# A change to a kernel

A Trainium2 kernel in Tile. Each change is traced through the code before it is run; then its result is given, and at the end why.

## The inputs

From the reference program:

~~~python
D_MODEL = 2048
BATCH = 1
SEQ = 512
DEPTH = 1
HEAD_DIM = 64
D_MIX = D_MODEL
N_MIXERS = 4
GROUP_WIDTH = D_MIX // N_MIXERS
N_HEADS_GROUP = GROUP_WIDTH // HEAD_DIM
DILATED_PATTERNS = ((128, 1), (512, 4), (2048, 16))
DIL_BLOCK = 128
SGU_CHUNK = 128
SGU_LN_EPS = 1e-5
MOBA_BLOCK = 256
MOBA_TOPK = 3
MOBA_Q_CHUNK = 16
RWKV_W_LORA = 96
RWKV_A_LORA = 96
RWKV_G_LORA = 256
RWKV_LN_EPS = 64e-5
RWKV_WIDTH = 3 * GROUP_WIDTH + RWKV_W_LORA + RWKV_A_LORA + RWKV_G_LORA
RWKV_SPLITS = (GROUP_WIDTH, GROUP_WIDTH + RWKV_W_LORA, 2 * GROUP_WIDTH + RWKV_W_LORA,
               3 * GROUP_WIDTH + RWKV_W_LORA, 3 * GROUP_WIDTH + RWKV_W_LORA + RWKV_A_LORA)
NUM_BUCKETS = 32
MAX_DISTANCE = 2048
D_FF = -(-8 * D_MODEL // (3 * 256)) * 256
QKV_WIDTH = 3 * GROUP_WIDTH
SGU_WIDTH = 2 * GROUP_WIDTH
IN_SPLITS = (QKV_WIDTH, QKV_WIDTH + SGU_WIDTH, 2 * QKV_WIDTH + SGU_WIDTH)
D_IN_PROJ = 2 * QKV_WIDTH + SGU_WIDTH + RWKV_WIDTH
NORM_EPS = 1e-6
NEG_INF = -1e30
~~~

The reference program's inputs, by name, type and shape:

~~~text
x: float32 [1, 512, 2048]
norm_mix_g: float32 [1, 2048]
w_in: float32 [1, 2048, 6080]
pos_bias: float32 [32, 16]
sgu_ln_g: float32 [1, 512]
sgu_w: float32 [1, 8, 128, 128]
sgu_b: float32 [1, 8, 128]
rwkv_mu: float32 [1, 1984]
rwkv_w0: float32 [1, 512]
rwkv_w2: float32 [1, 96, 512]
rwkv_a0: float32 [1, 512]
rwkv_a2: float32 [1, 96, 512]
rwkv_g2: float32 [1, 256, 512]
rwkv_k_k: float32 [1, 512]
rwkv_k_a: float32 [1, 512]
rwkv_r_k: float32 [1, 8, 64]
rwkv_lnx_g: float32 [1, 512]
rwkv_lnx_b: float32 [1, 512]
branch_norm_g: float32 [1, 2048]
w_out: float32 [1, 2048, 2048]
norm_ffn_g: float32 [1, 2048]
w_gate: float32 [1, 2048, 5632]
w_up: float32 [1, 2048, 5632]
w_down: float32 [1, 5632, 2048]
norm_final_g: float32 [2048]
~~~

## The kernel

This version passes the check below.

~~~python
import itertools
from contextlib import ExitStack
import concourse.bass as bass
import concourse.tile as tile
from concourse import mybir
from concourse._compat import with_exitstack
F32 = mybir.dt.float32
F32R = mybir.dt.float32r
AF = mybir.ActivationFunctionType
OP = mybir.AluOpType
PSUM = bass.MemoryType.PSUM
S = 512
D = 2048
KT = 16
H = 8
NG = 44
FG = 8
C = 64
NCH = S // C
NORM_EPS = 1e-6
LN_EPS = 64e-5
SGU_EPS = 1e-5
EXPH = 0.6065306597126334
TW = 640
BLK_D, BLK_B, BLK_C, BLK_A = 0, 16, 24, 36
V_NMG, V_NFG, V_FIN, V_BRG, V_MU = 0, 16, 32, 48, 64
V_W0, V_A0, V_KK, V_KA, V_RK, V_SB = 80, 84, 88, 92, 96, 100
NV = 108
M_ID, M_RA, M_16, M_LVL, M_BLK = 0, 128, 256, 320, 448
NM = 450
@with_exitstack
def hybrid_kernel(ctx, tc, xT, wi, wt, wo, wgu, wdn, vec, rows, sgw, w2a2, g2, pbias, cmask, oneh, addc, out):
    nc = tc.nc
    pe, dv, ac, gp = nc.tensor, nc.vector, nc.scalar, nc.gpsimd
    cpool = ctx.enter_context(tc.tile_pool(name="cpool", bufs=1))
    wp = ctx.enter_context(tc.tile_pool(name="wp", bufs=1))
    p2 = ctx.enter_context(tc.tile_pool(name="p2", bufs=79))
    p1 = ctx.enter_context(tc.tile_pool(name="p1", bufs=8))
    ps = ctx.enter_context(tc.tile_pool(name="ps", bufs=1, space=PSUM))
    dpool = ctx.enter_context(tc.tile_pool(name="dpool", bufs=1, space=bass.MemoryType.DRAM))
    ctx.enter_context(tc.manual_schedule())
    def t2(name, shape=(128, 512), dt=F32):
        return p2.tile(list(shape), dt, name=name, tag="s2")
    def th(name, shape=(128, 4, C)):
        return p1.tile(list(shape), F32, name=name, tag="sh", bufs=14)
    def t1(name, shape=(128, 8), dt=F32):
        return p1.tile(list(shape), dt, name=name, tag="s1")
    def pm(name):
        return ps.tile([128, 512], F32, name=name, tag="pm", bufs=4)
    def px(name):
        return ps.tile([128, 512], F32, name=name, tag="px", bufs=4)
    chunks = []
    tok_group = 0
    for g in range(16):
        for kq in range(4):
            chunks.append(wi[g, kq])
        for _ in range({7: 2, 11: 1, 15: 1}.get(g, 0)):
            for kq in range(8):
                chunks.append(wt[tok_group, kq])
            tok_group += 1
    for g in range(8):
        for br in (3, 1, 2):
            chunks.append(wo[g, br])
    for g in range(8):
        chunks.append(wo[g, 0])
    ffg = []
    b = 0
    while b < NG:
        n = min(FG, NG - b)
        ffg.append((b, n))
        b += n
    for b0, n in ffg:
        for b in range(b0, b0 + n):
            for kq in range(4):
                chunks.append(wgu[b, kq])
        for dp in range(8):
            for kq in range(n // 4):
                chunks.append(wdn[dp, b0 // 4 + kq])
    raws, parts = {}, {}
    st = dict(dma=0, split=0, use=0)
    PF, SP = 3, 2
    def issue_dma():
        i = st["dma"]
        if i >= len(chunks):
            return
        st["dma"] += 1
        raws[i] = wp.tile([128, 4, 256], F32, name="wraw", bufs=3)
        nc.sync.dma_start(raws[i].rearrange("p k n -> p (k n)"), chunks[i].rearrange("p k n -> p (k n)"))
    def issue_split():
        i = st["split"]
        if i >= len(chunks):
            return
        st["split"] += 1
        r = raws.pop(i)
        if i >= len(chunks) - 8:
            hi, lo = ([t2(n, (128, 2, 256), F32R) for _ in range(2)] for n in ("whi", "wlo"))
            for u in range(2):
                ac.activation(hi[u], r[:, 2 * u:2 * u + 2], AF.Copy)
                dv.tensor_sub(lo[u], r[:, 2 * u:2 * u + 2], hi[u].bitcast(F32))
            parts[i] = (hi, lo)
            return
        hi = wp.tile([128, 4, 256], F32R, name="whi", tag="wsp", bufs=4)
        lo = wp.tile([128, 4, 256], F32R, name="wlo", tag="wsp", bufs=4)
        ac.activation(hi, r, AF.Copy)
        dv.tensor_sub(lo, r, hi.bitcast(F32))
        parts[i] = (hi, lo)
    def dma_first(k):
        if k == 0:
            raws[0] = wp.tile([128, 4, 256], F32, name="wraw", bufs=3)
            st["dma"] = 1
        nc.sync.dma_start(raws[0][:, k], chunks[0][:, k])
    def split_first(k):
        if k == 0:
            parts[0] = tuple(wp.tile([128, 4, 256], F32R, name=n, tag="wsp", bufs=4) for n in ("whi", "wlo"))
            st["split"] = 1
        hi, lo = parts[0]
        ac.activation(hi[:, k], raws[0][:, k], AF.Copy)
        dv.tensor_sub(lo[:, k], raws[0][:, k], hi[:, k].bitcast(F32))
    def next_chunk():
        i = st["use"]
        st["use"] += 1
        ahead = 2 if i + SP >= len(chunks) - 8 else 0
        while st["dma"] <= min(i + PF + ahead, len(chunks) - 1):
            issue_dma()
        while st["split"] <= min(i + SP - 1 + ahead, len(chunks) - 1):
            issue_split()
        return parts.pop(i)
    def gemm(nchunk, rhs, on_block):
        acc = [None, None]
        for c in range(nchunk):
            hi, lo = next_chunk()
            for b in range(2):
                if c == 0:
                    acc[b] = pm(f"acc{b}")
                for k in range(4):
                    xh, xl = rhs(c, k)
                    wh = hi[:, k, b * 128:(b + 1) * 128]
                    wl = lo[:, k, b * 128:(b + 1) * 128]
                    pe.matmul(acc[b], wh, xh, start=(c == 0 and k == 0), stop=False)
                    pe.matmul(acc[b], wh, xl, start=False, stop=False)
                    pe.matmul(acc[b], wl, xh, start=False, stop=(c == nchunk - 1 and k == 3))
                if c == nchunk - 1:
                    on_block(b, acc[b])
                yield
    def gemm_tok(on_tok):
        acc = [None] * 4
        for c in range(8):
            hi, lo = (x.rearrange("p (k u) n -> p k (u n)", k=2) for x in next_chunk())
            for i in range(4):
                if c == 0:
                    acc[i] = pm(f"acc{i % 2}")
                ic = slice(i * 128, (i + 1) * 128)
                for k in range(2):
                    th_, tl = xh[2 * c + k][:, ic], xl[2 * c + k][:, ic]
                    pe.matmul(acc[i], th_, hi[:, k], start=(c == 0 and k == 0), stop=False)
                    pe.matmul(acc[i], th_, lo[:, k], start=False, stop=False)
                    pe.matmul(acc[i], tl, hi[:, k], start=False, stop=(c == 7 and k == 1))
                if c == 7:
                    on_tok(i, acc[i])
                if i % 2:
                    yield
    xr = []
    xh, xl = [], []
    vc = cpool.tile([128, NV], F32, name="vc")
    cm = cpool.tile([128, NM], F32, name="cm")
    R1 = cpool.tile([128, 512], F32, name="R1")
    eps = cpool.tile([128, 3], F32, name="eps")
    ones = cpool.tile([128, 1], F32, name="ones")
    for e, v in enumerate((NORM_EPS, SGU_EPS, LN_EPS)):
        gp.memset(eps[:, e:e + 1], v)
    ac.activation(R1[:, 0:1], eps[:, 0:1], AF.Copy)
    nc.scalar.dma_start(vc, vec)
    gp.memset(ones, 1.0)
    for j in range(KT):
        t = t2("xraw")
        xr.append(t)
        nc.sync.dma_start(t, xT[:, j, :])
        if j < 4:
            dma_first(j)
        elif j in (7, 11):
            issue_dma()
    nc.sync.dma_start(cm, cmask)
    ident = cm[:, M_ID:M_ID + 128]
    blk2 = cm[:, M_BLK:M_BLK + 2]
    mRA = cm[:, M_RA:M_RA + 128]
    def half4(col):
        return cm[:, None, col:col + C].to_broadcast([128, 4, C])
    def vcol(i):
        return vc[:, i:i + 1]
    class RowNorm:
        def __init__(self, blocks=range(4), n=D):
            self.blocks, self.n = blocks, n
        def add(self, sq):
            self.acc = px("pacc")
            for i in self.blocks:
                pe.matmul(self.acc[:, i:i + 1], sq[:, i * 128:(i + 1) * 128], ones, start=True, stop=True)
        def root(self):
            r = self.r = t1("rn", (128, 4))
            cc = slice(self.blocks[0], self.blocks[-1] + 1)
            ac.activation(r[:, cc], self.acc[:, cc], AF.Sqrt, scale=1.0 / self.n, bias=eps[:, 0:1])
            dv.reciprocal(r[:, cc], r[:, cc])
        def spread(self):
            p = px("pR")
            for i in self.blocks:
                pe.transpose(p[:, i * 128:(i + 1) * 128], self.r[:, i:i + 1].to_broadcast([128, 128]), ident)
            return p
    norm1 = RowNorm()
    def split_x(j):
        h_, l_ = t2("xhi", dt=F32R), t2("xlo", dt=F32R)
        xh.append(h_)
        xl.append(l_)
        g = vcol(V_NMG + j)
        ac.activation(h_, xr[j], AF.Copy, scale=g)
        if j < 4:
            split_first(j)
        dv.scalar_tensor_tensor(l_, xr[j], g, h_.bitcast(F32), op0=OP.mult, op1=OP.subtract)
    for j in range(8):
        split_x(j)
    def rhs_x(c, k):
        kt = 4 * c + k
        return xh[kt], xl[kt]
    tdram = dpool.tile([16, TW], F32, name="tdram")
    def tables():
        pb = t1("pb", (32, 16))
        oh = [t2("oh", (32, TW // 2)) for _ in range(2)]
        ad = [t2("ad", (16, TW // 2)) for _ in range(2)]
        nc.sync.dma_start(pb, pbias)
        for u in range(2):
            cc = slice(u * TW // 2, (u + 1) * TW // 2)
            nc.sync.dma_start(oh[u], oneh[:, cc])
            nc.sync.dma_start(ad[u], addc[:, cc])
        for _ in range(8):
            yield
        for u in range(2):
            p = px("pt")
            pe.matmul(p[:16, :TW // 2], pb, oh[u], start=True, stop=True)
            dv.tensor_add(ad[u], p[:16, :TW // 2], ad[u])
            nc.sync.dma_start(tdram[:, u * TW // 2:(u + 1) * TW // 2], ad[u])
            yield
    class RW:
        pass
    rw = RW()
    rw.ready = {}
    rw.wait = []
    def d_block(j, acc):
        p = t2("pblk")
        if rw.wait is not None:
            ac.activation(p, acc, AF.Copy)
            rw.wait.append(lambda: d_shift(j, p, p))
        else:
            d_shift(j, p, acc)
    def d_shift(j, p, acc):
        d = t2("pd")
        dv.tensor_mul(p, acc, R1)
        ac.activation(d[:, 0:1], p[:, 0:1], AF.Copy, scale=-1.0)
        dv.tensor_sub(d[:, 1:], p[:, 0:511], p[:, 1:])
        if j in (0, 1):
            o = t2("wdad")
        elif j in (2, 3):
            if j == 2:
                rw.gd = []
            o = t2("gd")
            rw.gd.append(o)
        else:
            kind, half = ((1, 0), (0, 0), (1, 1), (0, 1), (2, 0), (2, 1))[(j - 4) // 2]
            o = t2("rkv")
            later = ((kind, 2 * half + j % 2), o)
        dv.scalar_tensor_tensor(o, d, vcol(V_MU + j), p, op0=OP.mult, op1=OP.add)
        if j < 4:
            rw.ready["blk", j] = o
        else:
            rw.ready[later[0]] = o
    def rwkv_pre():
        w2t = [t2("w2a2", (96, 512)) for _ in range(2)]
        for u in range(2):
            nc.sync.dma_start(w2t[u], w2a2[:, u])
        while ("blk", 1) not in rw.ready:
            yield
        yield
        wad = [t2("th"), rw.ready["blk", 1]]
        ac.activation(wad[0][:96], rw.ready["blk", 0][:96], AF.Tanh)
        yield
        smask = t2("smask")
        gp.memset(smask, 1.0)
        gp.memset(smask.rearrange("p (c t) -> p c t", t=C)[:, :, 0:1], 0.0)
        rw.pend = t1("pend", (128, 4, NCH))
        rw.RA, rw.BK, rw.q = [None] * 4, [None] * 4, [None] * 4
        rw.cs, rw.a, rw.P, rw.PI, rw.rn = [], [], [], [], [None] * 4
        yield
        for hp in range(4):
            pw, pa = px("pw"), px("pa")
            for u, p in ((0, pw), (1, pa)):
                pe.matmul(p, w2t[u][:, hp * 128:(hp + 1) * 128], wad[u][:96], start=True, stop=True)
            sg, a = t2("sg"), t2("a")
            ac.activation(sg, pw, AF.Sigmoid, bias=vcol(V_W0 + hp))
            ac.activation(a, pa, AF.Sigmoid, bias=vcol(V_A0 + hp))
            cs = t2("cs")
            dv.tensor_tensor_scan(cs, smask, sg, 0.0, op0=OP.mult, op1=OP.add)
            dv.tensor_scalar(a, a, -1.0, None, op0=OP.add)
            rw.cs.append(cs)
            rw.a.append(a)
            yield
        while ("blk", 3) not in rw.ready:
            yield
        for u in range(2):
            ac.activation(rw.gd[u], rw.gd[u], AF.Sigmoid)
        yield
        for hp in range(4):
            cs3 = rw.cs[hp].rearrange("p (c t) -> p c t", t=C)
            P, PI = t2("P"), t2("PI")
            ac.activation(P, rw.cs[hp], AF.Exp, scale=-EXPH)
            ac.activation(rw.pend[:, hp, :], cs3[:, :, C - 1], AF.Exp, scale=-EXPH)
            ac.activation(PI, rw.cs[hp], AF.Exp, scale=EXPH)
            rw.P.append(P)
            rw.PI.append(PI)
            yield
        del rw.cs
        for half in range(2):
            hps = (2 * half, 2 * half + 1)
            while (1, hps[1]) not in rw.ready:
                yield
            sq = {}
            for hp in hps:
                sq[hp] = t2("sqk")
                ac.activation(sq[hp], rw.ready[1, hp], AF.Square, scale=vcol(V_KK + hp))
            yield
            yield
            p = px("pss")
            for hp in hps:
                for i in range(4):
                    o = 4 * (hp % 2) + i
                    pe.matmul(p[:, 2 * o:2 * o + 2], sq[hp][:, i * 128:(i + 1) * 128], blk2, start=True, stop=True)
            rn = t1("rnk", (128, 2, 4, 2))
            dv.tensor_scalar(rn, p[:, 0:16].rearrange("p (a i e) -> p a i e", a=2, i=4), 1e-24, None, op0=OP.max)
            ac.activation(rn, rn, AF.Sqrt)
            dv.reciprocal(rn, rn)
            for hp in hps:
                rw.rn[hp] = rn[:, hp % 2]
            yield
            live = [pre_pair(hp) for hp in hps]
            while live:
                g = live.pop(0)
                if next(g, "end") != "end":
                    live.append(g)
                    yield
        side.append(rwkv_chain())
        side.append(rwkv_inv())
        yield
        while (2, 3) not in rw.ready:
            yield
        yield
        for i in range(4):
            vt = t2("vt")
            p = px("pvt")
            for hp in range(4):
                pe.transpose(p[:, hp * 128:(hp + 1) * 128], rw.ready[2, hp][:, i * 128:(i + 1) * 128], ident)
            ac.activation(vt, p, AF.Copy)
            rw.vt.append(vt)
            yield
        rw.ready.clear()
    rw.vt = []
    def pre_pair(hp):
        kkr, rb = t2("kkr"), t2("rb", (128, 4, 2, C))
        k = rw.ready.pop((1, hp))
        ac.activation(kkr, k, AF.Copy, scale=vcol(V_KK + hp))
        ac.activation(rb, rw.rn[hp][:, :, :, None].to_broadcast([128, 4, 2, C]), AF.Copy)
        p = px("prk")
        for i in range(4):
            pe.transpose(p[:, i * 128:(i + 1) * 128], rb[:, i].rearrange("p e t -> p (e t)"), ident)
        dv.tensor_mul(kkr, kkr, p)
        yield
        P3 = rw.P[hp].rearrange("p (c t) -> p c t", t=C)
        PI3 = rw.PI[hp].rearrange("p (c t) -> p c t", t=C)
        a = rw.a[hp]
        RA = [t2("RA", (128, 4, 2, C)) for _ in range(2)]
        BK = [t2("BK", (128, 4, 2, C)) for _ in range(2)]
        kk3 = kkr.rearrange("p (c t) -> p c t", t=C)
        for q in range(2):
            cc = slice(4 * q, 4 * q + 4)
            ac.activation(RA[q][:, :, 1, 0:1], kk3[:, cc, 0:1], AF.Copy, scale=-1.0)
            dv.scalar_tensor_tensor(RA[q][:, :, 1, 1:], kk3[:, cc, 1:], -1.0, P3[:, cc, 0:C - 1], op0=OP.mult, op1=OP.mult)
        yield
        kp = t2("kp")
        dv.tensor_scalar(kp, a, vcol(V_KA + hp), None, op0=OP.mult)
        dv.scalar_tensor_tensor(kp, kp, 1.0, k, op0=OP.add, op1=OP.mult)
        yield
        dv.scalar_tensor_tensor(kkr, a, 1.0, kkr, op0=OP.add, op1=OP.mult)
        for q in range(2):
            cc = slice(4 * q, 4 * q + 4)
            dv.tensor_mul(BK[q][:, :, 0, :], kk3[:, cc], PI3[:, cc])
        yield
        kp3 = kp.rearrange("p (c t) -> p c t", t=C)
        for q in range(2):
            cc = slice(4 * q, 4 * q + 4)
            dv.tensor_mul(BK[q][:, :, 1, :], kp3[:, cc], PI3[:, cc])
        yield
        while (0, hp) not in rw.ready:
            yield
        r = rw.ready.pop((0, hp))
        r3 = r.rearrange("p (c t) -> p c t", t=C)
        for q in range(2):
            cc = slice(4 * q, 4 * q + 4)
            dv.tensor_mul(RA[q][:, :, 0, :], r3[:, cc], P3[:, cc])
        rw.RA[hp], rw.BK[hp] = RA, BK
        yield
        dv.scalar_tensor_tensor(kp, r, vcol(V_RK + hp), kp, op0=OP.mult, op1=OP.mult)
        yield
        yield
        p = px("pbon")
        for i in range(4):
            pe.matmul(p[:, i * 2:i * 2 + 2], kp[:, i * 128:(i + 1) * 128], blk2, start=True, stop=True)
        if hp == 0:
            rw.bon = t1("bon", (128, 4, 8))
        dv.tensor_copy(rw.bon[:, :, 2 * hp:2 * hp + 2], p[:, 0:8].rearrange("p (i h) -> p i h", h=2))
        yield
    rw.inv = {}
    rw.done = 0
    def turned(name, w):
        p = px("pxx")
        t = th(name)
        for hp in range(4):
            pe.transpose(p[0:64, hp * 128:(hp + 1) * 128], w[:, hp, :], ident)
        for e in range(2):
            ac.activation(t[64 * e:64 * e + 64], p[0:64].rearrange("p (h e v) -> p h e v", h=4, e=2)[:, :, e, :], AF.Copy)
        return t
    def each_head(name, w, m):
        p = px(name)
        p3 = p[:, 0:256].rearrange("p (h v) -> p h v", h=4)
        for h in range(H):
            o = slice(64 * (h % 2), 64 * (h % 2) + 64)
            pe.matmul(p3[o, h // 2, :], w[o, h // 2, :], m[o, h // 2, :], start=True, stop=True)
        return p3
    NB = 16
    def m16():
        m = cm[:, M_16:M_16 + 64].rearrange("p (b t) -> p b t", t=NB)
        return m[:, None].to_broadcast([128, 4, 4, NB])
    def blocks4(t):
        return t.rearrange("p h (b t) -> p h b t", t=NB)
    def scratch(t, ci, n):
        return bass.AP(tensor=t.tensor, offset=t.offset + ci * 8 * NB * NB, ap=[[NB, 128], [32 * NB * NB, 4 * n], [1, NB]])
    def rwkv_inv():
        for q4 in range(2):
            dL = dpool.tile([128, NB * NB], F32, name="dL", tag="dL", bufs=2)
            dX = dpool.tile([2, 128, NB * NB], F32, name="dX", tag="dX", bufs=2)
            got = []
            for ci in range(4):
                c = 4 * q4 + ci
                while c > rw.done + 3:
                    yield
                gm = [t2("gm", (128, 4, 2, C)) for _ in range(2)]
                for q in range(2):
                    p = px("pg")
                    p3 = p.rearrange("p (h a) -> p h a", h=4)
                    for u in range(4):
                        h = 2 * u + q
                        rr = slice(64 * q, 64 * q + 64)
                        pe.matmul(p3[:, u, :], rw.BK[h // 2][q4][rr, ci].rearrange("p a t -> p (a t)"),
                                  rw.RA[h // 2][q4][rr, ci].rearrange("p a t -> p (a t)"), start=True, stop=True)
                    dv.tensor_mul(gm[q].rearrange("p h a t -> p h (a t)"), p3,
                                  mRA[:, None, :].to_broadcast([128, 4, 128]))
                yield
                LT, Lm, Ld = th("LT"), th("Lm"), p1.tile([128, 4, NB], F32, name="Ld", bufs=2)
                dv.tensor_copy(LT[0:64], gm[0][0:64, :, 1, :])
                ac.activation(LT[64:128], gm[1][0:64, :, 1, :], AF.Copy)
                dv.tensor_mul(blocks4(Lm), blocks4(LT), m16())
                dv.tensor_reduce(Ld, Lm.rearrange("p h (b t) -> p h t b", t=NB), axis=mybir.AxisListType.X, op=OP.add)
                nc.sync.dma_start(scratch(dL, ci, 1), Ld)
                got.append((gm, LT))
                yield
            W, tmp = th("W", (128, NB, NB)), th("tmp", (128, NB, NB))
            XX = t2("XX", (128, 2, NB, NB))
            nc.sync.dma_start(W.rearrange("p s t -> p (s t)"), dL)
            gp.memset(XX[:, 0], 0.0)
            gp.memset(XX[:, 0].rearrange("p s t -> p (s t)")[:, 0:NB * NB:NB + 1], 1.0)
            yield
            yield
            X = XX[:, 0]
            for s in range(NB - 1):
                n, m = NB - 1 - s, s + 1
                t = tmp[:, 0:n, 0:m]
                dv.tensor_mul(t, W[:, s, s + 1:, None].to_broadcast([128, n, m]), X[:, None, s, 0:m].to_broadcast([128, n, m]))
                dv.tensor_add(X[:, s + 1:, 0:m], X[:, s + 1:, 0:m], t)
                if s % 3 == 2:
                    yield
            dv.tensor_copy(XX[:, 1].rearrange("p t s -> p s t"), X)
            nc.sync.dma_start(dX.rearrange("m p a -> p m a"), XX.rearrange("p m s t -> p m (s t)"))
            for ci in range(4):
                side.append(rwkv_fin(4 * q4 + ci, *got[ci], dX))
            del got, gm, LT, W, tmp, XX, X, t
            yield
    def rwkv_fin(c, gm, LT, dX):
        while c > rw.done + 2:
            yield
        cq, ci = divmod(c, 4)
        Xd = p1.tile([128, 2, 4, NB], F32, name="Xd", bufs=3)
        nc.sync.dma_start(Xd.rearrange("p m h t -> p (m h) t"), scratch(dX, ci, 2))
        yield
        yield
        X, XT = th("X"), th("XT")
        for u, x in enumerate((X, XT)):
            dv.tensor_mul(blocks4(x), Xd[:, u, :, None, :].to_broadcast([128, 4, 4, NB]), m16())
        yield
        Z = th("Z")
        dv.tensor_mul(Z, each_head("pz", LT, X), half4(M_LVL))
        yield
        X2 = th("X")
        dv.tensor_add(X2, each_head("pzt", XT, Z), X)
        yield
        XT = turned("XT", X2)
        Z = th("Z")
        dv.tensor_mul(Z, each_head("pz", LT, X2), half4(M_LVL + 64))
        yield
        XT2 = th("XT")
        dv.tensor_add(XT2, each_head("pzt", Z, XT), XT)
        XT = XT2
        while len(rw.vt) < 4:
            yield
        UV = t2("UV", (128, H, C))
        i, odd = divmod(c, 2)
        dv.tensor_copy(UV[64:128], rw.vt[i][64 * odd:64 * odd + 64].rearrange("p (h v) -> p h v", h=H))
        bk = t2("bktok", (128, 4, 128))
        p = px("pbk")
        for hp in range(4):
            pe.transpose(p[:, hp * 128:(hp + 1) * 128],
                         rw.BK[hp][cq][:, ci].rearrange("p a t -> p (a t)"), ident)
        ac.activation(bk, p.rearrange("p (h a) -> p h a", h=4), AF.Copy)
        yield
        p = px("pzl")
        pl3 = p[:, 0:256].rearrange("p (h v) -> p h v", h=4)
        for h in range(H):
            o = slice(64 * (h % 2), 64 * (h % 2) + 64)
            pe.matmul(pl3[o, h // 2, :], gm[h % 2][64:128, h // 2, 1, :], UV[64:128, h, :], start=True, stop=True)
        zl = th("zl")
        ac.activation(zl, pl3, AF.Copy)
        rw.inv[c] = (gm, bk, XT, UV, zl)
        yield
    ybr = {}
    def rwkv_post(c, py3):
        i, odd = divmod(c, 2)
        if c == 0:
            rw.lnt = [t2("lnt") for _ in range(2)]
            rw.g2t = [t2("g2t") for _ in range(2)]
            for u in range(2):
                nc.scalar.dma_start(rw.lnt[u], rows[1 + u:2 + u].to_broadcast([128, 512]))
                nc.scalar.dma_start(rw.g2t[u], g2[:, u])
        if not odd:
            ybr.setdefault(3, []).append(t2("yD"))
        y = ybr[3][i]
        y3 = y.rearrange("p (h v) -> p h v", h=H)
        st6 = t1("st6", (128, 4, 6))
        mv = t1("mv", (128, 4, 2))
        for hp in range(4):
            dv.bn_stats(st6[:, hp, :], py3[:, hp, :])
            dv.bn_aggr(mv[:, hp, :], st6[:, hp, :])
        rs = t1("rs", (128, 4))
        ac.activation(rs, mv[:, :, 1], AF.Sqrt, bias=eps[:, 2:3])
        yc = th("yc")
        dv.tensor_sub(yc, py3, mv[:, :, 0:1].to_broadcast([128, 4, C]))
        dv.reciprocal(rs, rs)
        for e in range(2):
            o = slice(64 * e, 64 * e + 64)
            dv.tensor_mul(y3[64 * odd:64 * odd + 64, e:H:2, :], yc[o], rs[o, :, None].to_broadcast([64, 4, C]))
        if not odd:
            return
        yield
        pg2 = px("pg2")
        for k2 in range(2):
            pe.matmul(pg2, rw.gd[k2][:, i * 128:(i + 1) * 128], rw.g2t[k2], start=(k2 == 0), stop=(k2 == 1))
        dv.tensor_mul(y, y, rw.lnt[0])
        dv.tensor_add(y, y, rw.lnt[1])
        bt = t2("bt", (128, H, C))
        dv.tensor_mul(bt, rw.vt[i].rearrange("p (h v) -> p h v", h=H), rw.bon[:, i, :, None].to_broadcast([128, H, C]))
        dv.tensor_add(y3, y3, bt)
        dv.tensor_mul(y, y, pg2)
        yield
        if c + 1 == NCH:
            rw.vt = None
            yield from branch_norm(3)
    def rwkv_chain():
        St = None
        for c in range(NCH):
            while c not in rw.inv:
                yield
            gm, bk, XT, UV, zl = rw.inv.pop(c)
            i, odd = divmod(c, 2)
            zs = zl
            if c:
                pz = px("pz0")
                pz3 = pz[:, 0:256].rearrange("p (h v) -> p h v", h=4)
                for h in range(H):
                    o = slice(64 * (h % 2), 64 * (h % 2) + 64)
                    pe.matmul(pz3[o, h // 2, :], rw.RA[h // 2][c // 4][o, c % 4, 1, :], St[o, h // 2, :],
                              start=True, stop=True)
                zs = th("zs")
                dv.tensor_add(zs, pz3, zl)
                yield
            pu3 = each_head("pu", XT, zs)
            ac.activation(UV[0:64, 0:8:2, :], pu3[0:64], AF.Copy)
            dv.tensor_copy(UV[0:64, 1:8:2, :], pu3[64:128])
            yield
            if c + 1 < NCH:
                pS = px("pS")
                pS3 = pS[:, 0:256].rearrange("p (h v) -> p h v", h=4)
                for h in range(H):
                    o = slice(64 * (h % 2), 64 * (h % 2) + 64)
                    pe.matmul(pS3[o, h // 2, :], bk[:, h // 2, o], UV[:, h, :], start=True, stop=True)
            py = px("py")
            py3 = py[:, 0:256].rearrange("p (h v) -> p h v", h=4)
            for h in range(H):
                o = slice(64 * (h % 2), 64 * (h % 2) + 64)
                pe.matmul(py3[o, h // 2, :], gm[h % 2][:, h // 2, 0, :], UV[:, h, :], start=True, stop=(c == 0))
                if c:
                    pe.matmul(py3[o, h // 2, :], rw.RA[h // 2][c // 4][o, c % 4, 0, :], St[o, h // 2, :],
                              start=False, stop=True)
            if c + 1 < NCH:
                if c:
                    dS = th("dS")
                    dv.tensor_add(dS, pS3, St)
                St = th("St")
                dv.tensor_mul(St, dS if c else pS3, rw.pend[:, :, c:c + 1].to_broadcast([128, 4, C]))
            rw.done = c + 1
            yield
            side.append(rwkv_post(c, py3))
        rw.RA = rw.BK = None
    def branch_norm(br):
        ss = t1("ss", (128, 4))
        for i in range(4):
            j = t2("junk")
            ac.activation(j, ybr[br][i], AF.Square, accum_out=ss[:, i:i + 1])
            if i == 1:
                yield
        ac.activation(ss, ss, AF.Sqrt, scale=1.0 / 512, bias=eps[:, 0:1])
        yield
        dv.reciprocal(ss, ss)
        for i in range(4):
            y = ybr[br][i]
            dv.tensor_scalar(y, y, ss[:, i:i + 1], None, op0=OP.mult)
        ybr["done", br] = True
        yield
    yh, yl = {}, {}
    def branch_T(br):
        for f in range(4):
            yh[br, f], yl[br, f] = t2("yhi", dt=F32R), t2("ylo", dt=F32R)
            p = px("pyT")
            for i in range(4):
                pe.transpose(p[:, i * 128:(i + 1) * 128], ybr[br][i][:, f * 128:(f + 1) * 128], ident)
            g = vcol(V_BRG + br * 4 + f)
            ac.activation(yh[br, f], p, AF.Copy, scale=g)
            dv.scalar_tensor_tensor(yl[br, f], p, g, yh[br, f].bitcast(F32), op0=OP.mult, op1=OP.subtract)
            yield
        del ybr[br]
        ybr["T", br] = True
    sg = {}
    def b_tok(part, i, acc):
        t = sg[part, i] = t2("btok")
        ac.activation(t, acc, AF.Gelu_apprx_tanh, scale=norm1.r[:, i:i + 1])
    def sgu():
        lg = t2("lng")
        nc.scalar.dma_start(lg, rows[0:1].to_broadcast([128, 512]))
        mv, sd = t1("mvs", (128, 4, 2)), t1("sd", (128, 4))
        for i in range(4):
            st6 = t1("st6", (128, 6))
            dv.bn_stats(st6, sg[1, i])
            dv.bn_aggr(mv[:, i], st6)
        yield
        ac.activation(sd, mv[:, :, 1], AF.Sqrt, bias=eps[:, 1:2])
        yield
        dv.reciprocal(sd, sd)
        for i in range(4):
            t = sg[1, i]
            dv.tensor_scalar(t, t, mv[:, i, 0:1], sd[:, i:i + 1], op0=OP.subtract, op1=OP.mult)
            dv.tensor_mul(t, t, lg)
            if i % 2:
                yield
        wT = [t2("sgw", (128, 4, 128)) for _ in range(2)]
        for u in range(2):
            nc.scalar.dma_start(wT[u], sgw[:, 4 * u:4 * u + 4])
        yield
        for u in range(2):
            dv.tensor_mul(wT[u], wT[u], mtri[:, None, :].to_broadcast([128, 4, 128]))
        yield
        ybr[1] = [sg[0, i] for i in range(4)]
        for i in range(4):
            p = px("pmix")
            for h in range(H):
                pe.matmul(p[:, h * 64:(h + 1) * 64], wT[h // 4][:, h % 4, :], sg[1, i][:, h * 64:(h + 1) * 64],
                          start=True, stop=True)
            p3 = p.rearrange("p (h c) -> p h c", h=H)
            t = t2("mixb")
            dv.tensor_add(t.rearrange("p (h c) -> p h c", h=H), p3,
                          vc[:, V_SB:V_SB + H, None].to_broadcast([128, H, 64]))
            dv.tensor_mul(sg[0, i], sg[0, i], t)
            yield
        sg.clear()
        yield from branch_norm(1)
    att = {}
    def a_block(mix, j, acc):
        kind, hp = divmod(j, 4)
        o = att[mix, kind, hp] = t2("qkv")
        if kind == 0:
            dv.scalar_tensor_tensor(o, acc, 0.125, R1, op0=OP.mult, op1=OP.mult)
        else:
            dv.tensor_mul(o, acc, R1)
    def v_tok(mix, i, acc):
        att[mix, i] = t2("avt")
        ac.activation(att[mix, i], acc, AF.Copy, scale=norm1.r[:, i:i + 1])
    def attention(mix, br):
        vt = [att.pop((mix, i)) for i in range(4)]
        E = {}
        yf = []
        def load_E(hp):
            for u in range(2):
                E[2 * hp + u] = t2("E")
                row = tdram[mix * 8 + 2 * hp + u:mix * 8 + 2 * hp + u + 1, :]
                src = bass.AP(tensor=row.tensor, offset=row.offset, ap=[[1, 128], [1, 512]])
                nc.scalar.dma_start(E[2 * hp + u], src)
        load_E(0)
        class Head:
            def __init__(self, hp, e):
                self.h, self.e, self.hp = 2 * hp + e, e, hp
                self.rr = slice(64 * e, 64 * e + 64)
                self.q = att[mix, 0, hp][self.rr]
                self.k = att[mix, 1, hp][self.rr]
                self.nm, self.den = t1("nm", (128, 4)), t1("den", (128, 4))
            def split(self):
                rr, oo = self.rr, slice(64 - self.rr.start, 128 - self.rr.start)
                qs, ks, kl = self.s = t2("qs", dt=F32R), t2("ks", dt=F32R), t2("kl", dt=F32R)
                ac.activation(qs[rr], self.q, AF.Copy)
                ac.activation(ks[rr], self.k, AF.Copy)
                dv.tensor_sub(qs[oo], self.q, qs[rr].bitcast(F32))
                ac.activation(ks[oo], self.k, AF.Copy)
                dv.tensor_sub(kl[rr], self.k, ks[rr].bitcast(F32))
            def scores(self, i):
                n = (i + 1) * 128
                if i == 3:
                    self.P = {}
                if i:
                    self.bank, self.tile = px("psc"), t2("s")
                o, s = (x[:, 0:n] if i else x[:, 384:512] for x in (self.bank, self.tile))
                self.P[i] = s
                cc = slice(i * 128, (i + 1) * 128)
                qs, ks, kl = self.s
                if i:
                    pe.matmul(o, qs[:, cc], ks[:, 0:n], start=True, stop=False)
                    pe.matmul(o, qs[self.rr, cc], kl[self.rr, 0:n], start=False, stop=True)
                else:
                    pe.matmul(o, self.q[:, cc], self.k[:, 0:n], start=True, stop=True)
                nm = self.nm[:, i:i + 1]
                dv.tensor_tensor_reduce(out=s, in0=o, in1=E[self.h][:, n - 1::-1],
                                        scale=-1.0, scalar=3e38, op0=OP.add, op1=OP.min, accum_out=nm)
                ac.activation(s, s, AF.Exp, scale=-1.0, bias=nm, accum_out=self.den[:, i:i + 1])
            def turn(self, js):
                p, t = px("ppt"), t2("pts")
                at = 0
                for j in js:
                    a0 = at
                    for i in range(j, 4):
                        pe.transpose(p[:, at:at + 128], self.P[i][:, j * 128:(j + 1) * 128], ident)
                        at += 128
                    self.T[j] = t[:, a0:at]
                if self.e:
                    dv.tensor_copy(t[:, 0:at], p[:, 0:at])
                else:
                    ac.activation(t[:, 0:at], p[:, 0:at], AF.Copy)
        def start(hp):
            hs = Head(hp, 0), Head(hp, 1)
            hs[0].split()
            return hs
        nxt = start(0)
        yield
        for hp in range(4):
            if hp < 3:
                load_E(hp + 1)
            h0, h1 = hh = nxt
            h0.T, h1.T = {}, {}
            h0.scores(3)
            h0.scores(2)
            h1.split()
            yield
            h0.scores(0)
            h0.scores(1)
            yield
            h1.scores(3)
            h1.scores(2)
            yield
            h0.turn((0,))
            h1.scores(0)
            h1.scores(1)
            yield
            h0.turn((1, 3))
            h0.turn((2,))
            rb = t2("rb", (128, 4, 2, 64))
            for h in hh:
                dv.reciprocal(h.den, h.den)
                ac.activation(rb[:, :, h.e, :], h.den[:, :, None].to_broadcast([128, 4, 64]), AF.Copy)
            yield
            h1.turn((0,))
            h1.turn((1, 3))
            yield
            h1.turn((2,))
            if hp < 3:
                nxt = start(hp + 1)
            yield
            po = px("po")
            for j in range(4):
                for h in hh:
                    pe.matmul(po[h.rr, j * 128:], vt[j][:, h.h * 64:(h.h + 1) * 64], h.T[j], start=(j == 0), stop=(j == 3))
            yield
            p = px("prb")
            for i in range(4):
                pe.transpose(p[:, i * 128:(i + 1) * 128], rb[:, i].rearrange("p e t -> p (e t)"), ident)
            yf.append(t2("yA"))
            rb = rb.rearrange("p i e t -> p (i e t)")
            ac.activation(rb, p, AF.Copy)
            dv.tensor_mul(yf[hp], po, rb)
            del h0, h1, hh, h
            yield
        for hp in range(4):
            del att[mix, 0, hp], att[mix, 1, hp]
        E.clear()
        del vt
        sq = None
        for t in yf:
            s = t2("sq")
            ac.activation(s, t, AF.Square)
            if sq is not None:
                dv.tensor_add(s, sq, s)
            sq = s
        yield
        norm = RowNorm(n=512)
        norm.add(sq)
        norm.root()
        yield
        R = norm.spread()
        for f, t in enumerate(yf):
            dv.tensor_mul(t, t, R)
            if f % 2:
                yield
        for f, t in enumerate(yf):
            g = vcol(V_BRG + br * 4 + f)
            yh[br, f], yl[br, f] = t2("yhi", dt=F32R), t2("ylo", dt=F32R)
            ac.activation(yh[br, f], t, AF.Copy, scale=g)
            dv.scalar_tensor_tensor(yl[br, f], t, g, yh[br, f].bitcast(F32), op0=OP.mult, op1=OP.subtract)
            yield
    side = []
    def step_side(n=1):
        for _ in range(n):
            for s in list(side):
                if next(s, "end") == "end":
                    side.remove(s)
    mt = cpool.tile([128, 128], F32, name="mt")
    gp.memset(mt, 1.0)
    gp.affine_select(out=mt, in_=mt, pattern=[[1, 128]], compare_op=OP.is_ge, fill=0.0, base=0, channel_multiplier=-1)
    mtri = mt
    def run(g, n=1):
        for _ in g:
            step_side(n)
    def finish_all():
        while side:
            step_side()
    def sum_tiles(ts):
        while len(ts) > 1:
            a = ts.pop(0)
            dv.tensor_add(ts[0], a, ts[0])
            yield
    def in_norm():
        for n in (4, 2, 2):
            for _ in range(n):
                split_x(len(xh))
            yield
        sq = None
        while xr:
            for _ in range(2):
                t = xr.pop(0)
                ac.activation(t, t, AF.Square)
                if sq is not None:
                    dv.tensor_add(t, sq, t)
                sq = t
            yield
        norm1.add(sq)
        norm1.root()
        yield
        yield
        ac.activation(R1, norm1.spread(), AF.Copy)
        for f in rw.wait:
            f()
        rw.wait = None
    side.append(in_norm())
    side.append(tables())
    side.append(rwkv_pre())
    for g in range(8):
        run(gemm(4, rhs_x, lambda b, acc, g=g: d_block(2 * g + b, acc)))
    for part in (1, 0):
        run(gemm_tok(lambda i, acc: b_tok(part, i, acc)))
    for g in range(4):
        if g == 3:
            side.append(sgu())
        run(gemm(4, rhs_x, lambda b, acc: a_block(1, 2 * g + b, acc)))
    run(gemm_tok(lambda i, acc: v_tok(1, i, acc)))
    side.append(attention(1, 2))
    for g in range(4):
        run(gemm(4, rhs_x, lambda b, acc: a_block(0, 2 * g + b, acc)))
    run(gemm_tok(lambda i, acc: v_tok(0, i, acc)))
    finish_all()
    del xh, xl
    for br in (3, 1):
        for _ in branch_T(br):
            pass
    side.append(attention(0, 0))
    x2 = []
    for g in range(8):
        for b in range(2):
            x2.append(t2("x2"))
            nc.scalar.dma_start(x2[-1], xT[:, 2 * g + b, :])
        def rhs_y(c, k):
            br = (3, 1, 2)[c]
            return yh[br, k], yl[br, k]
        def add_x2(b, acc, g=g):
            dv.tensor_add(x2[2 * g + b], acc, x2[2 * g + b])
        run(gemm(3, rhs_y, add_x2))
    finish_all()
    for br in (3, 1, 2):
        for f in range(4):
            del yh[br, f], yl[br, f]
    fh, fl = [], []
    norm2 = RowNorm()
    late = []
    def split_x2(g, b, acc):
        j = 2 * g + b
        dv.tensor_add(x2[j], acc, x2[j])
        fh.append(t2("fhi", dt=F32R))
        ac.activation(fh[j], x2[j], AF.Copy, scale=vcol(V_NFG + j))
        if j:
            low_x2(j - 1)
            square_x2(j - 1)
        if j % 2:
            add_squares()
    def low_x2(j):
        fl.append(t2("flo", dt=F32R))
        dv.scalar_tensor_tensor(fl[j], x2[j], vcol(V_NFG + j), fh[j].bitcast(F32), op0=OP.mult, op1=OP.subtract)
    sqs = []
    def square_x2(j):
        sqs.append(t2("sq"))
        ac.activation(sqs[-1], x2[j], AF.Square)
    def add_squares(sqs=sqs, cc=slice(0, S)):
        if len(sqs) > 1:
            t = sqs.pop(0)
            dv.tensor_add(sqs[0][:, cc], t[:, cc], sqs[0][:, cc])
    def ffn_norm():
        while len(sqs) > 1:
            for _ in range(2):
                add_squares()
            yield
        norm2.add(sqs.pop(0))
        norm2.root()
        yield
        ac.activation(R2, norm2.spread(), AF.Copy)
    for g in range(8):
        run(gemm(1, lambda c, k: (yh[0, k], yl[0, k]),
                 lambda b, acc, g=g: split_x2(g, b, acc)))
    for f in range(4):
        del yh[0, f], yl[0, f]
    R2 = R1
    def rhs_f(c, k):
        kt = 4 * c + k
        return fh[kt], fl[kt]
    first = True
    for gi, (b0, n) in enumerate(ffg):
        hh, hl = [], []
        for b in range(n):
            hold = {}
            def on_gu(u, acc, b=b, hold=hold):
                if u == 0:
                    gs = hold["g"] = t2("gs")
                    dv.tensor_mul(gs, acc, R2)
                    ac.activation(gs, gs, AF.Silu)
                    return
                us = t2("us")
                dv.tensor_mul(us, acc, R2)
                dv.tensor_mul(us, us, hold["g"])
                hh.append(t2("hhi", dt=F32R))
                hl.append(t2("hlo", dt=F32R))
                ac.activation(hh[b], us, AF.Copy)
                dv.tensor_sub(hl[b], us, hh[b].bitcast(F32))
            gg = gemm(4, rhs_f, on_gu)
            if first:
                low_x2(KT - 1)
                square_x2(KT - 1)
                side.append(ffn_norm())
                first = False
            run(gg)
        if gi == len(ffg) - 1:
            break
        def rhs_h(c, k):
            kb = 4 * c + k
            return hh[kb], hl[kb]
        for dp in range(8):
            def on_dn(b, acc, dp=dp):
                x = x2[2 * dp + b]
                dv.tensor_add(x, acc, x)
            run(gemm(n // 4, rhs_h, on_dn))
    del fh, fl
    sq2 = [[], []]
    held = []
    def final(t):
        cc = slice(t * 256, t * 256 + 256)
        while len(sq2[t]) > 1:
            add_squares(sq2[t], cc)
            add_squares(sq2[t], cc)
            yield
        norm = RowNorm(range(2 * t, 2 * t + 2))
        yield
        norm.add(sq2[t].pop(0))
        norm.root()
        yield
        yield
        R3 = norm.spread()
        for g in range(0, KT, 2):
            o = wp.tile([128, 4, 256], F32, name="o", tag="wsp", bufs=4)
            for u in range(2):
                dv.scalar_tensor_tensor(o[:, u], x2[g + u][:, cc], vcol(V_FIN + g + u), R3[:, cc], op0=OP.mult, op1=OP.mult)
            nc.sync.dma_start(out[g * 128:(g + 2) * 128, cc].rearrange("(u p) t -> p u t", u=2), o[:, 0:2])
            if g % 4:
                yield
    for t in range(2):
        cc = slice(t * 256, t * 256 + 256)
        for dp in range(8):
            if t == 0:
                held.append(next_chunk())
            hi, lo = held[dp]
            acc = [pm("acc0"), px("acc1")]
            for ks, b in (((0, 1, 2), 0), ((0, 1, 2), 1), ((3,), 0), ((3,), 1)):
                for k in ks:
                    wh = hi[k // 2][:, k % 2, b * 128:(b + 1) * 128]
                    wl = lo[k // 2][:, k % 2, b * 128:(b + 1) * 128]
                    pe.matmul(acc[b][:, 0:256], wh, hh[k][:, cc], start=(k == 0), stop=False)
                    pe.matmul(acc[b][:, 0:256], wh, hl[k][:, cc], start=False, stop=False)
                    pe.matmul(acc[b][:, 0:256], wl, hh[k][:, cc], start=False, stop=(k == 3))
                if len(ks) > 1:
                    continue
                x = x2[2 * dp + b][:, cc]
                dv.tensor_add(x, acc[b][:, 0:256], x)
                if len(sq2[t]) > 1 and (t or b or dp % 2):
                    add_squares(sq2[t], cc)
                sq2[t].append(t2("sq"))
                ac.activation(sq2[t][-1][:, cc], x, AF.Square)
                step_side()
        side.append(final(t))
    finish_all()
def _constants():
    import math
    import numpy as np
    i = np.arange(128)
    cm = np.zeros((128, NM), np.float32)
    cm[:, M_ID:M_ID + 128] = np.eye(128)
    cm[:, M_BLK:M_BLK + 2] = i[:, None] // 64 == np.arange(2)[None, :]
    s, t = (i % 64)[:, None], np.arange(64)[None, :]
    cm[:, M_RA:M_RA + 64] = s <= t
    cm[:, M_RA + 64:M_RA + 128] = s < t
    cm[:, M_16:M_16 + 64] = s // 16 == t // 16
    for lv, b in enumerate((16, 32)):
        cm[:, M_LVL + 64 * lv:M_LVL + 64 * lv + 64] = (s // (2 * b) == t // (2 * b)) & ((s // b) % 2 == 1) & ((t // b) % 2 == 0)
    dist = np.arange(TW) - 127
    d0 = np.maximum(dist, 0)
    large = 16 + (np.log(np.maximum(d0, 1).astype(np.float32) / np.float32(16))
                  / np.float32(math.log(2048 / 16)) * np.float32(16)).astype(np.int32)
    bucket = np.where(d0 < 16, d0, np.minimum(large, 31))
    oneh = ((np.arange(32)[:, None] == bucket[None, :]) & (dist >= 0)[None, :]).astype(np.float32)
    cnt = (d0 <= 128).astype(np.float32) + (d0 % 4 == 0) + (d0 % 16 == 0)
    neg = np.float32(-1e30)
    addc = np.zeros((16, TW), np.float32)
    addc[0:8] = np.where((dist >= 0) & (cnt > 0), np.log(np.maximum(cnt, 1)), neg)
    addc[8:16] = np.where(dist >= 0, np.float32(0), neg)
    return cm, oneh, addc
def _layout(inp):
    import numpy as np
    f = lambda n: np.asarray(inp[n])
    col = lambda v: np.ascontiguousarray(v.reshape(-1, 128).T)
    x = f("x")[0]
    xT = np.ascontiguousarray(x.T.reshape(16, 128, 512).transpose(1, 0, 2))
    w_in = f("w_in")[0]
    pa, pb, pc, pd = w_in[:, :1536], w_in[:, 1536:2560], w_in[:, 2560:4096], w_in[:, 4096:]
    def d_cols(w):
        r, wd, k, v, ad, gd = np.split(w, (512, 608, 1120, 1632, 1728), axis=-1)
        z = np.zeros(w.shape[:-1] + (32,), w.dtype)
        return np.concatenate([wd, z, ad, z, gd, k[..., :256], r[..., :256], k[..., 256:], r[..., 256:], v], axis=-1)
    w = np.concatenate([d_cols(pd), pc[:, :1024], pa[:, :1024]], axis=1)
    wi = np.ascontiguousarray(w.reshape(4, 4, 128, 16, 256).transpose(3, 0, 2, 1, 4))
    w = np.concatenate([pb[:, 512:], pb[:, :512], pc[:, 1024:], pa[:, 1024:]], axis=1)
    wt = np.ascontiguousarray(w.reshape(8, 2, 128, 4, 512).transpose(3, 0, 2, 1, 4))
    wo = np.ascontiguousarray(f("w_out")[0].reshape(4, 4, 128, 8, 256).transpose(3, 0, 2, 1, 4))
    gu = np.stack([f("w_gate")[0].reshape(2048, 44, 128), f("w_up")[0].reshape(2048, 44, 128)], axis=2)
    wgu = np.ascontiguousarray(gu.reshape(4, 4, 128, 44, 256).transpose(3, 0, 2, 1, 4))
    wdn = np.ascontiguousarray(f("w_down")[0].reshape(11, 4, 128, 8, 256).transpose(3, 0, 2, 1, 4))
    vec = np.concatenate([col(f("norm_mix_g")[0]), col(f("norm_ffn_g")[0]), col(f("norm_final_g")),
                          col(f("branch_norm_g")[0]), col(d_cols(f("rwkv_mu")[0])), col(f("rwkv_w0")[0]),
                          col(f("rwkv_a0")[0]), col(f("rwkv_k_k")[0]), col(f("rwkv_k_a")[0]),
                          col(f("rwkv_r_k")[0].reshape(-1)), f("sgu_b")[0].T], axis=1)
    rows = np.stack([f("sgu_ln_g")[0], f("rwkv_lnx_g")[0], f("rwkv_lnx_b")[0]])
    sgw = f("sgu_w")[0].transpose(2, 0, 1)
    w2a2 = np.stack([f("rwkv_w2")[0], f("rwkv_a2")[0]], axis=1)
    g2 = f("rwkv_g2")[0].reshape(2, 128, 512).transpose(1, 0, 2)
    cm, oneh, addc = _constants()
    arrs = [xT, wi, wt, wo, wgu, wdn, vec, rows, sgw, w2a2, g2, f("pos_bias"), cm, oneh, addc]
    return [np.ascontiguousarray(a) for a in arrs]
_NAMES = ["xT", "wi", "wt", "wo", "wgu", "wdn", "vec", "rows", "sgw", "w2a2", "g2", "pbias", "cmask", "oneh", "addc"]
def kernel(**inputs):
    import numpy as np
    import concourse.bacc as bacc
    from concourse.bass_utils import run_bass_kernel_spmd
    nc = bacc.Bacc("TRN2", target_bir_lowering=False, num_devices=1)
    arrays, args = {}, []
    for name, a in zip(_NAMES, _layout(inputs)):
        arrays[f"in_{name}_dram"] = a
        args.append(nc.dram_tensor(f"in_{name}_dram", a.shape, mybir.dt.from_np(a.dtype), kind="ExternalInput").ap())
    args.append(nc.dram_tensor("out_0_dram", (D, S), F32, kind="ExternalOutput").ap())
    with tile.TileContext(nc) as tc:
        hybrid_kernel(tc, *args)
    r = run_bass_kernel_spmd(nc, [arrays], core_ids=[0])
    return np.ascontiguousarray(r.results[0]["out_0_dram"].T).reshape(1, S, D)
~~~

## The check

Each version is built for the chip and then run in the instruction-level simulator with its race detector on. The run must end, and the outputs must be finite and agree with the reference within bounds. A version can fail by a data race, a semaphore race, a deadlock, NaN or inf, wrong values, a read of memory that it has not written, or a refusal by the build. The simulator fills memory that was never written with NaN and refuses most reads of bytes that still belong to an earlier tile. Tile gives a tile its slot at its first write; tiles of one tag take their slots in the order in which the code first writes them, while other ready work may be reordered; a deadlock over slots is found when the kernel is built.

## Change 1, to the kernel above

~~~diff
--- before.py
+++ after.py
@@ -34,7 +34,7 @@
     pe, dv, ac, gp = nc.tensor, nc.vector, nc.scalar, nc.gpsimd
     cpool = ctx.enter_context(tc.tile_pool(name="cpool", bufs=1))
     wp = ctx.enter_context(tc.tile_pool(name="wp", bufs=1))
-    p2 = ctx.enter_context(tc.tile_pool(name="p2", bufs=79))
+    p2 = ctx.enter_context(tc.tile_pool(name="p2", bufs=76))
     p1 = ctx.enter_context(tc.tile_pool(name="p1", bufs=8))
     ps = ctx.enter_context(tc.tile_pool(name="ps", bufs=1, space=PSUM))
     dpool = ctx.enter_context(tc.tile_pool(name="dpool", bufs=1, space=bass.MemoryType.DRAM))
~~~

### Trace

1. The diff has one hunk: `p2`, whose only tag is "s2", drops from `bufs=79` to `bufs=76`. Every slot is 128 x 512 fp32, 2048 bytes a partition. No index, semaphore, PSUM tag or shape changes.

2. Space: SBUF use falls by 6144 bytes, so placement cannot fail. The question is whether 76 slots cover the largest set of live s2 tiles, and if not, whether a stalled first write can be relieved by work that does not sit behind it.

3. Number the `step_side` calls. Each 4-chunk `gemm` gives 8 and each `gemm_tok` 16. The d blocks take steps 1-64, the two `b_tok` products 65-80 and 81-96, and `a_block(1, ...)` begins at 97.

4. `rwkv_pre`: `in_norm` flushes `rw.wait` at step 14. The sigmoid pairs run 17-20, the `P`/`PI` pairs 22-25, the first half's `pre_pair`s 29-46, the second half's 50-67. `side.append(rwkv_chain())` and `rwkv_inv()` come at 68; `vt` is filled at 70-73. At most about 62 tiles are live here, so this phase fits.

5. `rwkv_inv`, first trip: gm for chunks 0-3 at 69, 71, 73, 75; substitution at 79-83; the fins are appended at 84. Fins 0, 1 and 2 run from 85, write `UV` and `bk` at 91 and fill `rw.inv` at 92. The chain finishes chunk 0 at 94 (`rw.done = 1`). The side list puts the chain before inv, so gm of chunk 4 is written at 94 as well. Fin 3 starts at 94 and reaches `pbk` at 100.

6. Count at step 96, by last access. `xh`/`xl` 32 (needed until step 192); `rw.gd` 2; `rw.RA` 8; `rw.BK` 8 (the q=0 halves still serve fin 3); `rw.vt` 4; `sg` 8, since `b_tok` part 0 wrote its last tiles at 95 and 96. That is 62. gm of chunks 1, 2, 3, 4 is 8, making 70. `UV` and `bk` of chunks 1 and 2 add 4, making 74. `rwkv_post(0, ...)` then writes two `lnt`, two `g2t` and one `yD`: 79, the old size exactly.

7. Does that alone hang with 76? The third row-load DMA waits on the ACT queue for a slot. Chunk 1's `pS` and `py` matmuls at step 97 need `UV`, whose copies precede the post in code order, and chunk weights already split. The earlier `py` bank is released by `bn_stats` and `yc` on VectorE, neither waiting for the DMA. Those matmuls can run and free gm, `bk` and `UV` of chunk 1, four slots. This stall resolves: 75 live.

8. Still in step 97, inv passes `while c > rw.done + 3` with `rw.done` 2 and c = 5 and writes two more gm tiles with `dv.tensor_mul(gm[q]...`. Live: 62 + `lnt`/`g2t` 4 + `yD` 1 + gm of chunks 2, 3, 4 (6) + `UV`, `bk` of chunk 2 (2) = 75, then 77. The second gm has no slot out of 76.

9. What can free one? The next release is chunk 2's gm, `bk` and `UV` at step 100. Its `pu` matmul needs `zs`, from `dv.tensor_add(zs, pz3, zl)` at step 98, on VectorE after the blocked multiply. The Trainium skill gives VectorE a strict FIFO queue, and the kernel asks for `tc.manual_schedule()`. `vt[0]` goes at step 100 through `dv.tensor_mul(bt, ...)`, also behind it. `BK` of q=0 goes after fin 3, whose `Z` multiply at 97 follows inv in the side list and is on VectorE too. `sg` waits for `sgu` at 121. No release lies ahead of the block.

10. Other phases. Attention 1 peaks near 72. The last feed-forward group holds 16 `x2`, 32 `fh`/`fl`, up to 8 `hh`/`hl`, 12 split weight tiles and two scratch tiles, about 70. The final section holds 32 weight tiles, 16 `x2` and 8 `hh`/`hl` plus squares. These fit.

11. Forecast: 77 slots are needed where in-order VectorE work cannot get past the block, and 76 exist. The cycle between gm of chunk 5 and chunk 2's `zs` should show at the build as a slot deadlock. The residual doubt is whether VectorE instructions can be reordered before issue under the manual schedule.

Verdict before the run: it deadlocks (chance of passing: 10 in 100).

### Result

The version deadlocked.

~~~text
DeadlockException: Deadlock detected!
Tile gm_2662 (needed by I-2674, InstTensorTensor from kernel.py::459) is waiting for a slot of tag 's2' of pool 'p2' (bufs=76); all of that tag's slots are held by BK_1351, BK_1352, BK_1377, BK_1378, BK_910, BK_911, BK_937, BK_938, RA_1349, RA_1350, RA_1375, RA_1376, RA_908, RA_909, RA_935, RA_936, UV_2383, bktok_2385, btok_1959, btok_1967, btok_1981, btok_1989, btok_2526, btok_2534, btok_2561, btok_2569, g2t_2588, g2t_2589, gd_525, gd_546, gm_1825, gm_1826, gm_1877, gm_1878, gm_2498, gm_2499, gm_2661, lnt_2586, lnt_2587, vt_1719, vt_1752, vt_1785, vt_1818, xhi_127, xhi_135, xhi_141, xhi_147,  [cut]
If the tiles on a line above must be live at the same time, raise bufs= for their tag or give some of them another tag.
  line 1117, in kernel: with tile.TileContext(nc) as tc:
~~~

## Trying a fix

Step 8 found it: gm_2662 is chunk 5's second gm, the 77th tile against 76. Four holders, lnt_2586, lnt_2587, g2t_2588 and g2t_2589, are loaded by rwkv_post(0) but read only in odd posts. A repair must keep them out of the peaks without new SBUF.

~~~diff
--- before.py
+++ after.py
@@ -538,10 +538,4 @@
     def rwkv_post(c, py3):
         i, odd = divmod(c, 2)
-        if c == 0:
-            rw.lnt = [t2("lnt") for _ in range(2)]
-            rw.g2t = [t2("g2t") for _ in range(2)]
-            for u in range(2):
-                nc.scalar.dma_start(rw.lnt[u], rows[1 + u:2 + u].to_broadcast([128, 512]))
-                nc.scalar.dma_start(rw.g2t[u], g2[:, u])
         if not odd:
             ybr.setdefault(3, []).append(t2("yD"))
@@ -564,4 +558,9 @@
             return
         yield
+        rw.lnt = [t2("lnt") for _ in range(2)]
+        rw.g2t = [t2("g2t") for _ in range(2)]
+        for u in range(2):
+            nc.scalar.dma_start(rw.lnt[u], rows[1 + u:2 + u].to_broadcast([128, 512]))
+            nc.scalar.dma_start(rw.g2t[u], g2[:, u])
         pg2 = px("pg2")
         for k2 in range(2):
~~~

Each odd post loads its four tiles after its yield and uses them at once. Live counts become 75 at step 96, 73 at 97 and 74 at 100, after fin 3 has read BK. A second peak, steps 120 and 121 with three new UV and bktok pairs plus lng, falls from 79 to 75. Values stay the same; the risk is a miscounted step, with one slot spare. Chance of passing: 86 in 100.

The patched version passed the check.

The patched version passed the check, though it was not run on a chip. It cures the fault with `bufs=76` kept. It gives up loading `lnt` and `g2t` once and early: sixteen DMAs replace four, and each odd post waits for its own. "A repair must keep them out of the peaks" claims too much, since keeping other `s2` tiles out would also do. The counts 73, 74 and 75 were not printed by the run.

## Why change 1 failed

The rule comes from the message: a tile's first write waits until a slot of its tag is free. When all are held, some release must be able to happen without the blocked write. On the in-order VectorE queue, the add that makes chunk 2's `zs` cannot pass the blocked multiply. Before the change, 79 slots held the 77 tiles here. At most the multiply had to wait for chunk 1's tiles, whose release does not depend on it.

On a chip. The build stops while the instructions are being ordered, so no program exists and nothing reaches a chip.

The trace in hindsight. The forecast was right, and steps 8 and 9 decided it. Step 10 leaves out the second trip of `rwkv_inv`: recounted from the code, the original loads leave 78 tiles live at step 120 and 79 at step 121. The build stopped earlier, so no run shows that peak alone. The patched version lowers it as well. The totals in steps 4 and 10 ("about 62", "near 72", "about 70") are rough, and no run settles them. The result agrees with step 9 on the doubt of step 11: no later VectorE work was moved ahead to free a slot.

To carry over. When a slot count of a shared tag is cut, count the live tiles at the steps where generators run ahead of their consumer, on every trip, then check whether some release can happen without the blocked write: on another engine with no dependence on it, or ahead of it in its own engine's queue.
